# A change to a kernel

A Trainium2 kernel in raw Bass. Each change is traced through the code before it is run; then its result is given, and at the end why.

## The inputs

From the reference program:

~~~python
D_MODEL = 1024
BATCH = 1
SEQ = 512
DEPTH = 1
CHUNK = 64
EPS = 1e-6
A_HEADS = 8
A_KV_HEADS = 2
A_HEAD_DIM = 64
A_GROUP = A_HEADS // A_KV_HEADS
A_WINDOW = 128
A_WINDOW_CHUNKS = A_WINDOW // CHUNK
REL_BUCKETS = 32
REL_MAX_DIST = 128
B_HEADS = 4
B_KEY_DIM = 128
B_VAL_DIM = 128
B_CONV = 4
B_CONV_CH = 2 * B_HEADS * B_KEY_DIM + B_HEADS * B_VAL_DIM
MEM_LEN = 256
X_HEADS = 4
X_HEAD_DIM = 128
N_GROUPS = 4
EXPERTS_PER_GROUP = 8
N_EXPERTS = N_GROUPS * EXPERTS_PER_GROUP
TOP_K_IN_GROUP = 2
D_EXPERT = 256
IN_SIZES = (A_HEADS * A_HEAD_DIM, A_KV_HEADS * A_HEAD_DIM, A_KV_HEADS * A_HEAD_DIM,
            B_HEADS * B_KEY_DIM, B_HEADS * B_KEY_DIM, B_HEADS * B_VAL_DIM, B_HEADS * B_VAL_DIM,
            B_HEADS, B_HEADS, D_MODEL, D_MODEL)
IN_COLS = sum(IN_SIZES)
kernel_name = "hybrid_swa_gdn_hmoe_block"
~~~

The reference program's inputs, by name, type and shape:

~~~text
x: float32 [1, 512, 1024]
mem: float32 [1, 256, 1024]
rel_bias_table: float32 [32, 8]
norm_mix_g: float32 [1, 1024]
w_in: float32 [1, 1024, 4872]
a_sink: float32 [1, 8]
b_conv_w: float32 [1, 4, 1536]
b_A_log: float32 [1, 4]
b_dt_bias: float32 [1, 4]
b_norm_g: float32 [1, 128]
w_up_a: float32 [1, 512, 1024]
w_up_b: float32 [1, 512, 1024]
w_out: float32 [1, 1024, 1024]
norm_x_g: float32 [1, 1024]
norm_mem_g: float32 [1, 1024]
w_cq: float32 [1, 1024, 512]
w_ck: float32 [1, 1024, 512]
w_cv: float32 [1, 1024, 512]
w_co: float32 [1, 512, 1024]
norm_ffn_g: float32 [1, 1024]
w_group_router: float32 [1, 1024, 4]
b_group_router: float32 [1, 4]
w_expert_router: float32 [1, 1024, 32]
b_expert_router: float32 [1, 32]
w_exp_gate: float32 [1, 32, 1024, 256]
w_exp_up: float32 [1, 32, 1024, 256]
w_exp_down: float32 [1, 32, 256, 1024]
norm_final_g: float32 [1024]
~~~

## The kernel

This version passes the check below. Parts that the changes do not touch are left out, as marked.

~~~python
import itertools
from contextlib import ExitStack
import numpy as np
import concourse.bass as bass
from concourse import mybir
F32 = mybir.dt.float32
F32R = mybir.dt.float32r
I32 = mybir.dt.int32
ALU = mybir.AluOpType
ACT = mybir.ActivationFunctionType
AX = mybir.AxisListType.X
P = 128
T = 512
NT = T // P
D = 1024
KD = D // P
EPS = 1e-6
A_HEADS, A_DIM, WIN = 8, 64, 64
A_KEYS = 3 * WIN
BIAS_W = 192
B_HEADS = 4
X_HEADS = 4
MEM = 256
NM = MEM // P
BUCKETS = 32
EXPERTS, GROUPS, PER_GROUP, FE = 32, 4, 8, 256
CAP = 64
ROUNDS = T // CAP
ROUND_SLOTS = CAP * EXPERTS
SLOTS = T * EXPERTS
PAD_DEST = 1 << 20
PAD = 4096
U32 = mybir.dt.uint32
RT_SLOT = KD * 36 + 36
LEVELS = [1, 2, 4, 8, 16, 32, 64]
BANKS = 8
TURN = 32
RING = 3
CHUNK_W = 2048
UNROLL = 6
EW = 2 * KD * FE + 2 * D
TURNS, REST = divmod(EXPERTS, UNROLL)
DEEP = 3
LAG = 4
BIG = 1e30
C_AQ, C_AK, C_BQ, C_BZ, C_AB, C_GA, C_GB = 0, 512, 768, 2304, 2816, 2824, 3848
K_ID, K_INCL, K_STRICT, K_ONES, K_M1T, K_LEVEL = 0, 1, 2, 3, 4, 5
K_COLS = (K_LEVEL + len(LEVELS)) * P
K_IOTA = K_COLS
K_GIOTA = K_IOTA + EXPERTS
K_BUCKET = K_GIOTA + GROUPS
K_SUM = K_BUCKET + BIAS_W
K_SLOT = K_SUM + 8
K_DEST = K_SLOT + CAP
K_HALF = K_DEST + 2 * NT
K_ALL = K_HALF + 1
# ... lines 57 to 85 left out
def pieces_after(job):
    k = job[0]
    if k in ("tA", "tk", "tAT", "tv"):
        return 1
    if k in ("P", "PX") and job[1] % 2:
        return 1 if job[2] < 5 else 2
    return 2 if k in ("u", "S") or job == ("w", 1) else 0
# ... lines 93 to 103 left out
    def chunk_pair(a, b):
        out = []
        for kind in ("G", "kk", "qk", "tA", "tk", "tAT", "tv"):
            out += [(kind, a), (kind, b)]
        for n in range(1, len(LEVELS)):
            out += [("P", a, n), ("P", b, n)]
            for c in (a, b):
                out.append(("PX", c, n))
        out += [("w", c) for c in (a, b) if c]
        for c in (a, b):
            out += [("u", c)] + [("o1", c)] * (c > 0) + [("S", c)] * (c < NT - 1) + [("o2", c)]
        return out
# ... lines 116 to 119 left out
        for _ in range(pieces_after(job)):
# ... lines 121 to 129 left out
    for half in range(2):
# ... lines 131 to 147 left out
SOFTMAX_AT = {("gb", 1): 0, ("sc", 2, 0): 1, ("sc", 3, 0): 2, ("gb", 5): 3}
ON_ACT = {"o2", "tAT", "w", "u", "ty", "ga", "gb", "pt", "pv", "aq", "ak", "av", "cq", "xs", "xp"}
def split(job):
    return job[0] in ("conv", "z", "ak", "aq", "gp", "ga", "gb", "ua", "ub", "wo", "cq", "co")
def low_in_place(c):
    return c[0] in ("ua", "ub") or c == ("wo", 0) or (c[0] == "w_in" and (c[1] < C_BQ or c[1] >= C_GA))
def emptied_by(job):
    if job[0] == "gp":
        return None
    return "act" if job[0] in ON_ACT or job[:2] == ("hT", "ffn") else "dve"
# ... lines 158 to 184 left out
def program(nc, x, mem, rel_bias_table, norm_mix_g, w_in, a_sink, b_conv_w, b_A_log, b_dt_bias, b_norm_g,
# ... lines 186 to 208 left out
    place = {c: n for n, c in enumerate(chunks)}
# ... lines 210 to 221 left out
    def before_part(m):
        return split_chunks[m - 2] if m >= 2 else None
# ... lines 224 to 233 left out
    bias_rows = nc.dram_tensor("bias_rows", (A_HEADS, WIN, BIAS_W), F32, kind="Internal").ap()
    h_rows = nc.dram_tensor("h_rows", (T, D), F32, kind="Internal").ap()
    slot_dest = nc.dram_tensor("slot_dest", (SLOTS, 1), I32, kind="Internal").ap()
    y_half = nc.dram_tensor("y_half", (2 * 2 * T, D // 2), F32, kind="Internal").ap()
    with ExitStack() as ctx:
        def sb(name, shape, dt=F32):
            return ctx.enter_context(nc.sbuf_tensor(name, shape, dt))
        def sem(name):
            return ctx.enter_context(nc.semaphore(name))
        bank = ctx.enter_context(nc.psum_tensor("bank", [P, BANKS, 512], F32))
        xres = sb("xres", [P, NT, D])
        with nc.sbuf_tensor("y_hi", [P, KD, T], F32R) as y_hi:
            pass
        hT = sb("hT", [P, KD, T])
        rows = sb("rows", [P, 2, D])
        with nc.sbuf_tensor("ring_low", [P, RING, CHUNK_W], F32R) as ring_low:
            pass
        ring = sb("ring", [P, RING, CHUNK_W])
        cst = sb("cst", [P, K_SLOT])
        ids = sb("ids", [P, 2 * NT], I32)
        TINY = 984
# ... lines 255 to 257 left out
        with nc.sbuf_tensor("arena", [P, arena_words], F32) as arena:
# ... lines 259 to 264 left out
        def cutter(buf, limit, start=0):
            top = [start] if buf is not tiny else tiny_at
            def cut(words, pattern=None, **kw):
                a = buf[:, top[0]:top[0] + words]
                top[0] += words
                assert top[0] <= limit, top[0]
                return a.rearrange(pattern, **kw) if pattern else a
            return cut
# ... lines 273 to 313 left out
        gain_out = arena[:, arena_words - D:arena_words]
# ... lines 315 to 330 left out
        table = cut(A_HEADS)
        squares, var, rstd, newton = cut(20), cut(32), cut(32), cut(32)
        xstat = tiny[:, tiny_at[0]:tiny_at[0] + 16 * NT]
        th16 = [cut(16) for _ in range(14)]
        (sp_m, sp_n, g_tok, beta, g_cum, g_last, gam, e_last, e_kd, s_bk, s_bgk, s_kd, s_bv, s_q) = th16
        rk16, neg_a, o_scale, one, neg_half = cut(16), cut(B_HEADS), cut(16), cut(1), cut(1)
        ss_qk = cut(32)
        stat2, sums2, o_stat = cut(48, "p (b n) -> p b n", b=2), cut(2 * A_HEADS, "p (b n) -> p b n", b=2), cut(16)
# ... lines 339 to 347 left out
        top_e, sel_e = cut(NT * 8, "p (t n) -> p t n", t=NT), cut(2 * NT, "p (t j) -> p t j", t=NT)
        oh = [cut(128, "p (t e) -> p t e", t=NT) for _ in range(3)]
        before = cut(160, "p (t e) -> p t e", t=NT + 1)
        wgt = [cut(4), cut(4)]
        pos_f = [cut(4), cut(4)]
        slot_f = [cut(4), cut(4)]
        slot_i = [cut(4).bitcast(I32), cut(4).bitcast(I32)]
        most_f, most_i = cut(1), cut(1).bitcast(I32)
        idx_all = cut(EXPERTS).bitcast(I32)
        idx = [cut(1).bitcast(I32) for _ in range(UNROLL)]
        cut = cutter(cst, K_COLS, K_M1T * P)
        at_slot = [cut(NT * CAP, "p (t s) -> p t s", t=NT) for _ in range(2)]
        dest_of = [cut(NT * EXPERTS, "p (t e) -> p t e", t=NT) for _ in range(2)]
        junk_e = cut(EXPERTS)
        y_all = cut(EXPERTS).bitcast(I32)
        y_idx = [cut(1).bitcast(I32) for _ in range(UNROLL)]
        vec_rows = rt[:, 832:832 + P]
        bias_f = rt[:, 640:640 + BIAS_W]
        def const(k):
            return cst[:, k * P:(k + 1) * P]
        ident = const(K_ID)
        def over_heads(m):
            return m.rearrange("p (o l) -> p o l", o=1).to_broadcast([P, B_HEADS, P])
        def per_head(s, c, n=P):
            return s[:, 4 * c:4 * c + 4].rearrange("p (h o) -> p h o", o=1).to_broadcast([P, B_HEADS, n])
        x_in = [sem(f"x_in{t}") for t in range(NT)]
        first_in = sem("first_in")
        small_in, late_in = sem("small_in"), sem("late_in")
        lead_in, lead_hi, diag_ready = sem("lead_in"), sem("lead_hi"), sem("diag_ready")
        mem_in = sem("mem_in")
        gains_in = sem("gains_in")
        chunk_in = [sem(f"chunk_in{i}") for i in range(RING)]
        w_hi, w_lo = sem("w_hi"), sem("w_lo")
# ... lines 381 to 384 left out
        emptied = {"act": sem("emptied_act"), "dve": sem("emptied_dve")}
        squared = sem("squared")
        rstd_ready = sem("rstd_ready")
        rows_ready = sem("rows_ready")
# ... lines 389 to 409 left out
        merged_ready = sem("merged_ready")
        res_ready = sem("res_ready")
        grp_ready, grp_exp = sem("grp_ready"), sem("grp_exp")
        before_ready = sem("before_ready")
        oh_ready, slots_ready = sem("oh_ready"), sem("slots_ready")
        listed, list_ready, idx_ready = sem("listed"), sem("list_ready"), sem("idx_ready")
        w_rt_ready, ffn_rstd, dest_ready = sem("w_rt_ready"), sem("ffn_rstd"), sem("dest_ready")
        w_loaded = [sem(f"w_loaded{b}") for b in range(UNROLL)]
        idx_set, gathering, turning, loading = sem("idx_set"), sem("gathering"), sem("turning"), sem("loading")
        gathered = [sem(f"gathered{b}") for b in range(UNROLL)]
        turned, turned_sb = sem("turned"), sem("turned_sb")
        gu_done, gth_ready, hid_ready = sem("gu_done"), sem("gth_ready"), sem("hid_ready")
        hidT_done, hidT_ready, down_done, y_sb = sem("hidT_done"), sem("hidT_ready"), sem("down_done"), sem("y_sb")
        y_out = [sem(f"y_out{b}") for b in range(DEEP)]
        putting = sem("putting")
        put_set, y_in = sem("put_set"), [sem(f"y_in{t}") for t in range(NT)]
        more_w, more_idx_in, more_idx, more_gathered = sem("more_w"), sem("more_idx_in"), sem("more_idx"), sem("more_gathered")
        more_turned, more_turned_sb, more_gu, more_gth = sem("more_turned"), sem("more_turned_sb"), sem("more_gu"), sem("more_gth")
        more_gated, more_hid, more_hidT, more_hidT_sb = sem("more_gated"), sem("more_hid"), sem("more_hidT"), sem("more_hidT_sb")
        more_down, more_y, more_out = sem("more_down"), sem("more_y"), sem("more_out")
        fin_ready, out_done = sem("fin_ready"), sem("out_done")
        scale_ready, scaled, early_fin = sem("scale_ready"), sem("scaled"), sem("early_fin")
        step = {k: sem("step_" + k) for k in ("act", "dve", "pool")}
        def steps(eng, own):
            counted = {}
            def count(s):
                counted[s.name] = counted.get(s.name, 0) + 1
                return counted[s.name]
            def mark(ins, s=own):
                ins.then_inc(s, 1)
                count(s)
            def after(ins, s=own):
                ins.then_inc(s, 1)
                eng.wait_ge(s, count(s))
            def tell(s):
                eng.sem_inc(s, 1)
                count(s)
            return after, mark, tell, counted
        def job_done(eng, job):
            eng.wait_ge(done, at[job] + 1)
        def job_empty(eng, job):
            eng.wait_ge(emptied[emptied_by(job)], nth[job])
        def chunk(c):
            return ring[:, place[c] % RING, :]
        def chunk_free(eng, c):
            if c in part_of and not low_in_place(c):
                eng.wait_ge(w_lo, part_of[c] + 1)
            else:
                job_done(eng, last_use[c])
        def parts_free(eng, m):
            if before_part(m):
                job_done(eng, last_use[before_part(m)])
        def split_columns(c):
            return slice(0, P) if c == ("w_in", C_AK) else slice(0, 256)
        def high_of_chunk(c):
            return w_high[:, part_of[c] % 2, :]
        def interleaved(c):
            return c[0] == "w_in" and c[1] < C_AK
        def landed(c):
            same = chunks[place[c] % RING:place[c] + 1:RING]
            return 16 * sum(4 if interleaved(one) else 2 for one in same)
        def low_of_chunk(c):
            return ring_low[:, place[c] % RING, :] if low_in_place(c) else w_low[:, part_of[c] % 2, :]
        def by_row(tile):
            return tile.rearrange("p (k c) -> p k c", c=256)
        def bank_of(job):
            return bank[:, bank_index[job], :]
        def columns(tile, n, odd):
            b = LEVELS[n]
            return tile.rearrange("p h (m two b) -> p h m two b", two=2, b=b)[:, :, :, int(odd), :]
        def half_bank(o, n):
            return o[:, 0:B_HEADS * P // 2].rearrange("p (h m b) -> p h m b", h=B_HEADS, b=LEVELS[n])
        def zs_of(job):
            _, n, tp = job
            return zs[:, 2 * tp:2 * tp + 2, 2 * n:2 * n + 2, :].rearrange("p t h d -> p t (h d)")
        def scores_of(t):
            n = A_KEYS if t else P
            return xres_flat[:, A_HEADS * A_KEYS * (t % 2):][:, 0:A_HEADS * n].rearrange("p (h k) -> p h k", h=A_HEADS)
        def per_a_head(t, i, n):
            return stat2[:, t % 2, 8 * i:8 * i + 8].rearrange("p (h o) -> p h o", o=1).to_broadcast([P, A_HEADS, n])
        NORM_TILES = {"mix": 0, "mem": NT, "x": NT + NM}
        HALF = P // 2
        def vector(v):
            return v.rearrange("(k p) -> k p", p=P)
        def everywhere(v, n):
            return v.to_broadcast([P, n])
        first = [
            (cst[:, 0:P], consts[:, 0:P]), (vec_rows[0:KD, :], vector(norm_mix_g[0])),
            (vec_rows[KD:2 * KD, :], vector(norm_x_g[0])), (vec_rows[2 * KD:3 * KD, :], vector(norm_mem_g[0])),
            (vec_rows[3 * KD:3 * KD + 48, :], b_conv_w[0].rearrange("w (i p) -> (w i) p", p=P)),
            (vec_rows[3 * KD + 48:4 * KD + 48, :], vector(norm_ffn_g[0])),
        ]
        small = [
            (cst[:, P:], consts[:, P:K_SLOT]), (rt[:, RT_SLOT:RT_SLOT + CAP + 2 * NT + 1], consts[:, K_SLOT:K_ALL]), (table[0:BUCKETS, :], rel_bias_table),
            (sink, everywhere(a_sink, A_HEADS)), (a_log, everywhere(b_A_log, B_HEADS)),
            (dt_b, everywhere(b_dt_bias, B_HEADS)), (gain_b, everywhere(b_norm_g, P)),
            (w_ab[:, :, 0:8], w_in[0, :, C_AB:C_AB + 8].rearrange("(k p) c -> p k c", p=P)),
        ]
        late = [
            (w_rt[:, :, 0:GROUPS], w_group_router[0].rearrange("(k p) c -> p k c", p=P)),
            (w_rt[:, :, GROUPS:36], w_expert_router[0].rearrange("(k p) c -> p k c", p=P)),
            (b_grp, everywhere(b_group_router, GROUPS)), (b_exp, everywhere(b_expert_router, EXPERTS)),
            (gain_e, norm_ffn_g[0].rearrange("(p k) -> p k", k=KD)),
            (ids[:, :], dest_ids), (slot_dest.rearrange("(p n) o -> p (n o)", p=P), pad_list),
        ]
        FIRST, SMALL, LATE = 16 * len(first), 16 * len(small), 16 * len(late)
        def y_total(b):
            return 16 * len(range(b, EXPERTS, DEEP))
        MORE = (ROUNDS - 1) * EXPERTS
        def rounds(eng):
            with eng.Fori(1, ROUNDS, 1) as r:
                with eng.Fori(0, EXPERTS, 1) as e:
                    yield r, e, r * EXPERTS + e - EXPERTS
        block = ctx.enter_context(nc.Block())
        def chunk_source(c, lo):
            kind, c0 = c
            if kind == "ua":
                return w_up_a[0, 4 * lo:4 * lo + 256, c0:c0 + 512].rearrange("(k p) c -> p k c", p=HALF)
            w, width = {"w_in": (w_in, 256), "ub": (w_up_b, 512), "wo": (w_out, 256), "ck": (w_ck, 256),
                        "cv": (w_cv, 256), "cq": (w_cq, 256), "co": (w_co, 512)}[kind]
            return w[0, :, c0:c0 + width].rearrange("(k p) c -> p k c", p=P)[lo:lo + HALF]
        def expert_parts(b):
            w = arena[:, b * EW:(b + 1) * EW] if b < UNROLL - 1 else ring[:, :, :].rearrange("p r w -> p (r w)")
            return [w[:, 0:KD * FE].rearrange("p (k f) -> p k f", k=KD),
                    w[:, KD * FE:2 * KD * FE].rearrange("p (k f) -> p k f", k=KD),
                    w[:, 2 * KD * FE:EW].rearrange("p (k n) -> p k n", k=2)]
        def expert_sources(e):
            pick = bass.ds(e, 1) if not isinstance(e, int) else slice(e, e + 1)
            return [w_exp_gate[0, pick].rearrange("o (p k) f -> (o p) k f", k=KD),
                    w_exp_up[0, pick].rearrange("o (p k) f -> (o p) k f", k=KD),
                    w_exp_down[0, pick].rearrange("o (k p) n -> (o p) k n", p=P)]
        @block.sync
        def _(sp):
            for t in range(NT):
                sp.dma_start(xres[:, t, :], x[0, t * P:(t + 1) * P, :]).then_inc(x_in[t], 16)
            def load_part(b, i):
                sp.dma_start(expert_parts(b)[i], expert_sources(b)[i]).then_inc(w_loaded[b], 16)
            for n, c in enumerate(chunks):
# ... lines 548 to 570 left out
                if n == place[("ub", 512)]:
                    job_done(sp, ("pt", NT - 1, 3))
                    for t in range(NT):
                        sp.dma_start(xres[:, t, :], x[0, t * P:(t + 1) * P, :]).then_inc(x_in[t], 16)
                if n == place[("wo", 768)]:
                    sp.wait_ge(merged_ready, KD)
# ... lines 577 to 595 left out
            for i in range(3):
                load_part(4, i)
            sp.dma_start(gain_out, norm_final_g.rearrange("(o d) -> o d", o=1).to_broadcast([P, D])).then_inc(gains_in, 16)
            def load_expert(i, b):
                parts, sources = expert_parts(b), expert_sources(i * UNROLL + b)
                sp.wait_ge(w_loaded[(b - 2) % UNROLL], i * 48 + (48 if b >= 2 else 0))
                sp.sem_inc(loading, 1)
                sp.wait_ge(gu_done, i * UNROLL + (b + 1 - UNROLL))
                for n in range(2):
                    sp.dma_start(parts[n], sources[n]).then_inc(w_loaded[b], 16)
                sp.wait_ge(down_done, i * UNROLL + (b + 1 - UNROLL))
                sp.dma_start(parts[2], sources[2]).then_inc(w_loaded[b], 16)
# ... lines 608 to 614 left out
                sp.wait_ge(down_done, EXPERTS)
                sp.wait_ge(listed, 16 * 2 * NT)
                for r, e, n in rounds(sp):
                    sp.wait_ge(more_down, n + 1)
                    for lo in (0, CAP):
                        sp.dma_start(y_all[lo:lo + CAP, :], slot_dest.rearrange("(s e) o -> s (e o)", e=EXPERTS)[bass.ds(r * CAP, CAP), :]).then_inc(more_idx_in, 16)
                    for part, src in zip(expert_parts(UNROLL - 1), expert_sources(e)):
                        sp.dma_start(part, src).then_inc(more_w, 16)
                sp.wait_ge(more_out, 16 * MORE)
            for b in range(DEEP):
                sp.wait_ge(y_out[b], y_total(b))
            y_of_tile = y_half.rearrange("(j t p h) c -> t p j (h c)", j=2, t=NT, h=2)
            for t in range(NT):
                for j in range(2):
                    sp.dma_start(arena[:, (2 * t + j) * D:(2 * t + j + 1) * D], y_of_tile[t, :, j, :]).then_inc(y_in[t], 16)
            for t in range(NT):
                sp.wait_ge(*((early_fin, t + 1) if t < 2 else (fin_ready, t - 1)))
                sp.dma_start(out[0, t * P:(t + 1) * P, :], xres[:, t, :]).then_inc(out_done, 16)
            sp.wait_ge(out_done, 16 * NT)
        @block.gpsimd
        def _(pool):
            after, _, _, _ = steps(pool, step["pool"])
            after(pool.memset(w_ab[:, :, 8:32], 0.0), ab_clear)
            after(pool.memset(neg_half, -0.5))
            def low_part(m):
                c = split_chunks[m]
                if not low_in_place(c):
                    parts_free(pool, m)
                pool.wait_ge(chunk_in[place[c] % RING], landed(c))
                pool.wait_ge(w_hi, m + 1)
                low, full, high = [by_row(tile)[:, :, split_columns(c)] for tile in (low_of_chunk(c), chunk(c), high_of_chunk(c).bitcast(F32))]
                after(pool.tensor_tensor(low, full, high, ALU.subtract), w_lo)
            def low_of_hT(phase, t):
                pool.wait_ge(h_hi_ready[phase], 2 * t + 2)
                s = (slice(0, P), slice(4, KD), slice(t * P, (t + 1) * P))
                after(pool.tensor_tensor(h_lo[s], hT[s], h_hi[s].bitcast(F32), ALU.subtract), pool_lo_ready[phase])
            lead = chunk(split_chunks[0])
            for half, ready in enumerate((lead_hi, w_hi)):
                s = slice(half * CHUNK_W // 2, (half + 1) * CHUNK_W // 2)
                pool.wait_ge(ready, 1)
                after(pool.tensor_tensor(w_low[:, 0, s], lead[:, s], w_high[:, 0, s].bitcast(F32), ALU.subtract), w_lo if half else step["pool"])
            for t in range(NT):
                low_of_hT("mix", t)
            job_done(pool, ("hT", "mix", NT - 1, 1))
            for job in jobs:
# ... lines 660 to 662 left out
                if job == ("z", 0, 0):
                    pool.wait_ge(squared, NT)
                    after(pool.memset(bias[:, :, :], -BIG), bias_clear)
                    pool.wait_ge(small_in, SMALL)
# ... lines 667 to 701 left out
                if k == "co" and c == 1:
                    n = 10 + job[1]
                    v, y, y2 = var[:, n:n + 1], rstd[:, n:n + 1], newton[:, n:n + 1]
                    pool.wait_ge(squared, n + 1)
                    after(pool.tensor_scalar(v, squares[:, n:n + 1], 1.0 / D, EPS, ALU.mult, ALU.add))
                    after(pool.tensor_tensor(y, v, neg_half, ALU.pow))
# ... lines 708 to 724 left out
            def column(table, rows_of, i, b):
                e = i * UNROLL + b
                return table[rows_of, e:e + 1] if isinstance(i, int) else table[rows_of, bass.ds(e, 1)]
            def gather(i, b):
                if not isinstance(i, int) or i * UNROLL + b >= DEEP:
                    pool.wait_ge(turned, i * UNROLL + (b + 1 - DEEP))
                pool.tensor_copy(idx[b][0:CAP, :], column(idx_all, slice(0, CAP), i, b)).then_inc(idx_set, 1)
                pool.wait_ge(idx_set, i * UNROLL + b + 1)
                pool.sem_inc(gathering, 1)
                pool.indirect_dma_start(out=xg[:, b % DEEP, :], out_offset=None, in_=h_rows,
                                        in_offset=bass.IndirectOffsetOnAxis(ap=idx[b][0:CAP, :], axis=0),
                                        bounds_check=last_row, oob_is_err=False).then_inc(gathered[b], 16)
            def scatter(at_y, y, s):
                pool.indirect_dma_start(out=y_half, out_offset=bass.IndirectOffsetOnAxis(ap=at_y, axis=0),
                                        in_=ysb[:, y, :], in_offset=None, bounds_check=last_half, oob_is_err=False).then_inc(s, 16)
            def put(i, b):
                e1 = i * UNROLL + (b + 1)
                pool.tensor_copy(y_idx[b], column(y_all, slice(0, P), i, b)).then_inc(put_set, 1)
                pool.wait_ge(put_set, e1)
                pool.wait_ge(y_sb, e1 + 2)
                pool.sem_inc(putting, 1)
                scatter(y_idx[b], b % DEEP, y_out[b % DEEP])
# ... lines 747 to 763 left out
            with pool.If(most > CAP):
# ... lines 765 to 769 left out
                for r, e, n in rounds(pool):
# ... lines 771 to 779 left out
                    pool.wait_ge(more_idx, n * 5 + 4)
                    pool.sem_inc(gathering, 1)
                    pool.tensor_tensor(idx[0][0:CAP, :], y_idx[1][0:CAP, :], idx[1][0:CAP, :], ALU.subtract).then_inc(more_idx, 1)
                    pool.wait_ge(more_idx, n * 5 + 5)
                    pool.sem_inc(gathering, 1)
                    pool.indirect_dma_start(out=xg[:, 0, :], out_offset=None, in_=h_rows,
                                            in_offset=bass.IndirectOffsetOnAxis(ap=idx[0][0:CAP, :], axis=0),
                                            bounds_check=last_row, oob_is_err=False).then_inc(more_gathered, 16)
                    pool.wait_ge(more_y, n + 2)
                    pool.sem_inc(gathering, 1)
                    scatter(y_idx[0], 0, more_out)
                    pool.wait_ge(more_out, n * 16 + 16)
            for t in range(2):
                pool.wait_ge(scaled, t + 1)
                pool.wait_ge(gains_in, 16)
                after(pool.tensor_tensor(xres[:, t, :], xres[:, t, :], gain_out, ALU.mult), early_fin)
        @block.tensor
        def _(pe):
            def chunk_here(c):
                pe.wait_ge(chunk_in[place[c] % RING], landed(c))
            def sums(o, pairs):
                for n, (l, r) in enumerate(pairs):
                    ins = pe.matmul(o, l, r, start=(n == 0), stop=(n == len(pairs) - 1))
                return ins
            def split_sums(o, pairs, count=None, place=0):
                count = count or len(pairs)
                for n, ((l_hi, l_lo), (r_hi, r_lo)) in enumerate(pairs, place):
                    pe.matmul(o, l_hi, r_hi, start=(n == 0), stop=False)
                    pe.matmul(o, l_hi, r_lo, start=False, stop=False)
                    ins = pe.matmul(o, l_lo, r_hi, start=False, stop=(n == count - 1))
                return ins
            def w_parts(c, kk, lo, n, k=KD):
                start = kk * (CHUNK_W // k) + lo
                return [part[:, start:start + n] for part in (high_of_chunk(c), low_of_chunk(c))]
            def y_parts(kk):
                return y_hi[:, kk, :], y_lo[:, kk, :]
            def h_parts(kk, columns=slice(0, T)):
                return h_hi[:, kk, columns], h_lo[:, kk, columns]
            def wide(c, k=KD):
                return chunk(c).rearrange("p (k c) -> p k c", k=k)
# ... lines 820 to 1013 left out
                        def merged_parts(kk):
                            if (q, tp, i) == (0, 0, 0):
                                pe.wait_ge(h_lo_ready["m"], kk + 1)
                            return h_parts(kk, slice(t * P, (t + 1) * P))
# ... lines 1018 to 1096 left out
            def turn(b, s):
                pe.sem_inc(turning, 1)
                for kk in range(KD):
                    src = xg[:, b % DEEP, :].rearrange("p (d k) -> p k d", k=KD)[:, kk, :]
                    ins = pe.transpose(bank[:, 0, CAP * kk:CAP * kk + CAP], src, ident[0:CAP, 0:CAP])
                ins.then_inc(s, 1)
            def turn_rows(i, b):
                pe.wait_ge(gathered[b], 16 * i + 16)
                turn(b, turned)
            def gate_up(b, x, s):
                gate, up, _ = expert_parts(b)
                for kk in range(KD):
                    for half in range(2):
                        for n, w in enumerate((gate, up)):
                            ins = pe.matmul(bank[CAP * half:CAP * half + CAP, 1, P * n:P * n + P], xgT[:, x, kk, :],
                                            w[:, kk, P * half:P * half + P], start=(kk == 0 and n == 0), stop=(kk == KD - 1),
                                            skip_group_check=True)
                ins.then_inc(s, 1)
            def down_rows(b, o, s):
                down = expert_parts(b)[2]
                for kk in range(2):
                    for half in range(2):
                        ins = pe.matmul(bank[CAP * half:CAP * half + CAP, o, :], hidT[:, CAP * kk:CAP * kk + CAP],
                                        down[:, kk, 512 * half:512 * half + 512], start=(kk == 0), stop=(kk == 1))
                ins.then_inc(s, 1)
            def expert(i, b, turn_next):
                e1 = i * UNROLL + b + 1
                pe.wait_ge(w_loaded[b], 48 * i + 48)
                pe.wait_ge(turned_sb, e1)
                gate_up(b, b % 2, gu_done)
                turn_next()
                pe.wait_ge(hid_ready, e1)
                pe.transpose(bank[:, 2, 0:P], hid, ident).then_inc(hidT_done, 1)
                pe.wait_ge(hidT_ready, e1)
                pe.wait_ge(y_sb, e1)
                down_rows(b, 4 + b % 2, down_done)
            turn_rows(0, 0)
            with pe.Fori(0, TURNS, 1) as i:
                for b in range(UNROLL):
                    expert(i, b, lambda: turn_rows(i + (b + 1) // UNROLL, (b + 1) % UNROLL))
            for b in range(REST):
                expert(TURNS, b, lambda: turn_rows(TURNS, b + 1) if b + 1 < REST else None)
            most = pe.value_load(most_i[0:1, :], min_val=0, max_val=T)
            with pe.If(most > CAP):
                pe.sem_inc(more_down, 1)
                pe.wait_ge(y_sb, EXPERTS + 2)
                for r, e, n in rounds(pe):
                    pe.wait_ge(more_gathered, n * 16 + 16)
                    turn(0, more_turned)
                    pe.wait_ge(more_w, n * 48 + 48)
                    pe.wait_ge(more_turned_sb, n + 1)
                    gate_up(UNROLL - 1, 0, more_gu)
                    pe.wait_ge(more_hid, n + 1)
                    pe.transpose(bank[:, 2, 0:P], hid, ident).then_inc(more_hidT, 1)
                    pe.wait_ge(more_hidT_sb, n + 1)
                    pe.wait_ge(more_y, n + 1)
                    down_rows(UNROLL - 1, 4, more_down)
        @block.scalar
        def _(act):
            after, _, _, _ = steps(act, step["act"])
            def copy(o, i, s, scale=1.0):
                after(nc.scalar.activation(o, i, ACT.Copy, scale=scale), s)
            for dst, src in first:
                act.dma_start(dst, src).then_inc(first_in, 16)
            def high_part(m):
                c = split_chunks[m]
                parts_free(act, m)
                act.wait_ge(chunk_in[place[c] % RING], landed(c))
                copy(*(by_row(tile)[:, :, split_columns(c)] for tile in (high_of_chunk(c), chunk(c))), w_hi)
            def high_of_hT(phase, t):
                for q in range(2):
                    job_empty(act, ("hT", phase, t, q))
                    copy(h_hi[:, 4 * q:4 * q + 4, t * P:(t + 1) * P], hT[:, 4 * q:4 * q + 4, t * P:(t + 1) * P], h_hi_ready[phase])
            def norm_rows(phase, tiles, source):
                base = NORM_TILES[phase]
                for t in range(tiles) if phase != "x" else []:
                    dst = rows[:, t % 2, :] if phase != "mem" else o_flat
                    if phase == "mix":
                        act.wait_ge(x_in[t], 16)
                    after(nc.scalar.activation(dst, source(t), ACT.Square, accum_out=squares[:, base + t:base + t + 1]), squared)
                if phase == "mix":
                    lead = chunk(split_chunks[0])
                    for half, (landed, n, ready) in enumerate(((lead_in, 16, lead_hi), (chunk_in[0], 32, w_hi))):
                        s = slice(half * CHUNK_W // 2, (half + 1) * CHUNK_W // 2)
                        act.wait_ge(landed, n)
                        copy(w_high[:, 0, s], lead[:, s], ready)
# ... lines 1183 to 1197 left out
            for n, job in enumerate(jobs):
# ... lines 1199 to 1212 left out
                if k == "bias":
                    act.wait_ge(biasf_ready, 1)
                    act.dma_start(bias_rows, bias_f[0:A_HEADS, :].rearrange("p (o c) -> p o c", o=1).to_broadcast([A_HEADS, WIN, BIAS_W])).then_inc(bias_out, 16)
                if job == ("conv", 8):
                    act.wait_ge(bias_out, 16)
# ... lines 1218 to 1341 left out
            def act_experts(i, count):
                for b in range(count):
                    e1, y = i * UNROLL + b + 1, b % DEEP
                    act.wait_ge(gu_done, e1)
                    nc.scalar.activation(gate_th, bank[:, 1, 0:P], ACT.Tanh, scale=0.5).then_inc(gth_ready, 1)
                    act.wait_ge(down_done, e1)
                    if not isinstance(i, int) or i * UNROLL + b >= DEEP:
                        act.wait_ge(y_out[y], i * (16 * UNROLL // DEEP) + 16 * (b // DEEP))
                    nc.scalar.activation(ysb[:, y, :], bank[:, 4 + b % 2, :], ACT.Copy).then_inc(y_sb, 1)
            for b in range(2):
                act.wait_ge(hrow_out[b], 16 * NT // 2)
# ... lines 1353 to 1356 left out
            most = act.value_load(most_i[0:1, :], min_val=0, max_val=T)
            with act.If(most > CAP):
                act.sem_inc(more_y, 1)
                for b in range(DEEP):
                    act.wait_ge(y_out[b], y_total(b))
                for r, e, n in rounds(act):
                    act.wait_ge(more_gu, n + 1)
                    nc.scalar.activation(gate_th, bank[:, 1, 0:P], ACT.Tanh, scale=0.5).then_inc(more_gth, 1)
                    act.wait_ge(more_down, n + 2)
                    nc.scalar.activation(ysb[:, 0, :], bank[:, 4, :], ACT.Copy).then_inc(more_y, 1)
            for b in range(DEEP):
                act.wait_ge(y_out[b], y_total(b))
            for t in range(NT):
                act.wait_ge(res_ready, 1 + t)
                after(nc.scalar.activation(rows[:, t % 2, :], xres[:, t, :], ACT.Square, accum_out=squares[:, 14 + t:15 + t]), squared)
                if t == 2:
                    act.wait_ge(scale_ready, 1)
                    for n in range(2):
                        after(nc.scalar.activation(xres[:, n, :], xres[:, n, :], ACT.Copy, scale=rstd[:, 14 + n:15 + n]), scaled)
        @block.vector
        def _(dve):
            after, mark, tell, counted = steps(dve, step["dve"])
            tt, ts, stt = nc.vector.tensor_tensor, nc.vector.tensor_scalar, nc.vector.scalar_tensor_tensor
            e = emptied["dve"]
            def rsqrt(o, v, n, s=None):
                tmp = newton[:, 0:n]
                after(ts(o.bitcast(I32), v.bitcast(I32), 1, None, ALU.arith_shift_right))
                after(ts(o.bitcast(I32), o.bitcast(I32), -1.0, 1597463007.0, ALU.mult, ALU.add))
                for i in range(3):
                    after(tt(tmp, o, o, ALU.mult))
                    after(stt(out=tmp, in0=tmp, scalar=-0.5, in1=v, op0=ALU.mult, op1=ALU.mult))
                    after(stt(out=o, in0=tmp, scalar=1.5, in1=o, op0=ALU.add, op1=ALU.mult), (s if i == 2 else None) or step["dve"])
            def rms(base, n, s=None):
                dve.wait_ge(squared, base + n)
                after(ts(var[:, 0:n], squares[:, base:base + n], 1.0 / D, EPS, ALU.mult, ALU.add))
                rsqrt(rstd[:, base:base + n], var[:, 0:n], n, s)
            after(nc.vector.memset(one, 1.0))
            for t in range(0, NT, 2):
                rms(t, 2)
                if t == 0:
                    dve.wait_ge(first_in, FIRST)
                for tile in (t, t + 1):
                    after(ts(diag[:, tile], ident, rstd[:, tile:tile + 1], None, ALU.mult), diag_ready)
            def tap(i, s):
                n = 3 * KD + 12 * (3 - s) + i
                return cols[:, n:n + 1]
            def silu(i):
                dve.wait_ge(th_ready, i + 1)
                after(stt(out=qkv[:, i, :], in0=conv_th[:, i % 2, :], scalar=1.0, in1=conv_y[:, i % 2, :], op0=ALU.add, op1=ALU.mult), silu_ready)
            def low_of_hT(phase, t):
                dve.wait_ge(h_hi_ready[phase], 2 * t + 1)
                s = (slice(0, P), slice(0, 4), slice(t * P, (t + 1) * P))
                after(tt(h_lo[s], hT[s], h_hi[s].bitcast(F32), ALU.subtract), h_lo_ready[phase])
            for job in jobs:
# ... lines 1411 to 1651 left out
                if k == "pos":
                    for j in range(2):
                        after(stt(out=junk_e, in0=oh[j][:, c, :], scalar=1.0, in1=o[:, 0:EXPERTS], op0=ALU.mult, op1=ALU.mult, accum_out=pos_f[j][:, c:c + 1]))
                    tell(e)
                    for j in range(2):
                        after(ts(at_slot[j][:, c, :], slot_iota, pos_f[j][:, c:c + 1], None, ALU.is_equal), list_ready if j else step["dve"])
                if k == "ls":
                    after(ts(junk_e[0:CAP, :], o[0:CAP, 0:EXPERTS], float(T - PAD), -float(T), ALU.is_ge, ALU.mult))
                    after(stt(out=idx_all[0:CAP, :], in0=o[0:CAP, 0:EXPERTS], scalar=float(PAD), in1=junk_e[0:CAP, :], op0=ALU.add, op1=ALU.add), idx_ready)
                    after(ts(y_all, o[:, 0:EXPERTS], 2.0, half_id, ALU.mult, ALU.add), idx_ready)
                    tell(e)
                    bc = lambda a, n: a.rearrange("p (t o) -> p t o", o=1).to_broadcast([P, NT, n])
                    largest = top_e[:, :, 0]
                    after(nc.vector.tensor_reduce(r6, l_g[:, :, 0:GROUPS], AX, ALU.max))
                    after(tt(g1[:, :, :], l_g[:, :, 0:GROUPS], bc(r6, GROUPS), ALU.subtract), grp_ready)
                    after(tt(r4, top_e[:, :, 1], largest, ALU.subtract), grp_ready)
                    for j in range(2):
                        after(stt(out=slot_f[j], in0=pos_f[j], scalar=float(EXPERTS), in1=sel_e[:, :, j], op0=ALU.mult, op1=ALU.add))
                        after(nc.vector.tensor_copy(slot_i[j], slot_f[j]), slots_ready)
                if k == "most":
                    after(nc.vector.tensor_reduce(most_f, o[:, 0:EXPERTS], AX, ALU.max))
                    after(nc.vector.tensor_copy(most_i, most_f))
                    tell(e)
                    dve.wait_ge(grp_exp, 2)
                    after(nc.vector.tensor_reduce(r5, g1[:, :, :], AX, ALU.add))
                    after(ts(r6, r4, 1.0, None, ALU.add))
                    after(tt(r5, r5, r6, ALU.mult))
                    after(nc.vector.reciprocal(wgt[0], r5))
                    after(tt(wgt[1], wgt[0], r4, ALU.mult))
            gain_slots = gain_e.rearrange("p (k o) -> p k o", o=1).to_broadcast([P, KD, CAP])
            def dve_experts(i, count):
                for b in range(count):
                    e1 = i * UNROLL + b + 1
                    dve.wait_ge(turned, e1)
                    tt(xgT[:, b % 2, :, :], bank[:, 0, :].rearrange("p (k s) -> p k s", k=KD), gain_slots, ALU.mult).then_inc(turned_sb, 1)
                    dve.wait_ge(gth_ready, e1)
                    nc.vector.scalar_tensor_tensor(out=gated, in0=gate_th, scalar=1.0, in1=bank[:, 1, 0:P], op0=ALU.add, op1=ALU.mult).then_inc(step["dve"], 1)
                    dve.wait_ge(step["dve"], e1 + counted[step["dve"].name])
                    nc.vector.scalar_tensor_tensor(out=hid, in0=gated, scalar=0.5, in1=bank[:, 1, P:2 * P], op0=ALU.mult, op1=ALU.mult).then_inc(hid_ready, 1)
                    dve.wait_ge(hidT_done, e1)
                    nc.vector.tensor_copy(hidT, bank[:, 2, 0:P]).then_inc(hidT_ready, 1)
            with dve.Fori(0, TURNS, 1) as i:
                dve_experts(i, UNROLL)
            dve_experts(TURNS, REST)
            counted[step["dve"].name] += EXPERTS
            most = dve.value_load(most_i[0:1, :], min_val=0, max_val=T)
            with dve.If(most > CAP):
                for r, e, n in rounds(dve):
                    dve.wait_ge(more_turned, n + 1)
                    tt(xgT[:, 0, :, :], bank[:, 0, :].rearrange("p (k s) -> p k s", k=KD), gain_slots, ALU.mult).then_inc(more_turned_sb, 1)
                    dve.wait_ge(more_gth, n + 1)
                    nc.vector.scalar_tensor_tensor(out=gated, in0=gate_th, scalar=1.0, in1=bank[:, 1, 0:P], op0=ALU.add, op1=ALU.mult).then_inc(more_gated, 1)
                    dve.wait_ge(more_gated, n + 1)
                    nc.vector.scalar_tensor_tensor(out=hid, in0=gated, scalar=0.5, in1=bank[:, 1, P:2 * P], op0=ALU.mult, op1=ALU.mult).then_inc(more_hid, 1)
                    dve.wait_ge(more_hidT, n + 1)
                    nc.vector.tensor_copy(hidT, bank[:, 2, 0:P]).then_inc(more_hidT_sb, 1)
            dve.wait_ge(gains_in, 16)
            def add(t):
                for j in range(2):
                    dve.wait_ge(y_in[t], 32)
                    ins = stt(out=xres[:, t, :], in0=arena[:, (2 * t + j) * D:(2 * t + j + 1) * D], scalar=wgt[j][:, t:t + 1], in1=xres[:, t, :], op0=ALU.mult, op1=ALU.add)
                    after(ins, res_ready if j else step["dve"])
            for t in range(2):
                add(t)
            add(2)
            rms(14, 2, scale_ready)
            add(3)
            rms(16, 2)
            for t in (2, 3):
                after(stt(out=xres[:, t, :], in0=xres[:, t, :], scalar=rstd[:, 14 + t:15 + t], in1=gain_out, op0=ALU.mult, op1=ALU.mult), fin_ready)
_INS = ['x', 'mem', 'rel_bias_table', 'norm_mix_g', 'w_in', 'a_sink', 'b_conv_w', 'b_A_log', 'b_dt_bias', 'b_norm_g', 'w_up_a', 'w_up_b', 'w_out', 'norm_x_g', 'norm_mem_g', 'w_cq', 'w_ck', 'w_cv', 'w_co', 'norm_ffn_g', 'w_group_router', 'b_group_router', 'w_expert_router', 'b_expert_router', 'w_exp_gate', 'w_exp_up', 'w_exp_down', 'norm_final_g']
def kernel(**inputs):
    import concourse.bacc as bacc
    from concourse.bass_utils import run_bass_kernel_spmd
    nc = bacc.Bacc("TRN2", target_bir_lowering=False, num_devices=1)
    named = [(n, np.ascontiguousarray(inputs[n])) for n in _INS]
    named += list(zip(("consts", "dest_ids", "pad_list"), constants()))
    arrays, args = {}, []
    for name, a in named:
        arrays[f"in_{name}"] = a
        args.append(nc.dram_tensor(f"in_{name}", a.shape, mybir.dt.from_np(a.dtype), kind="ExternalInput").ap())
    args.append(nc.dram_tensor("result", (1, T, D), F32, kind="ExternalOutput").ap())
    program(nc, *args)
    r = run_bass_kernel_spmd(nc, [arrays], core_ids=[0])
    return r.results[0]["result"]
~~~

## The check

Each version is built for the chip and then run in the instruction-level simulator with its race detector on. The run must end, and the outputs must be finite and agree with the reference within bounds. A version can fail by a data race, a semaphore race, a deadlock, NaN or inf, wrong values, a read of memory that it has not written, or a refusal by the build. The simulator fills memory that was never written with NaN and refuses most reads of bytes that still belong to an earlier tile.

## Change 1, to the kernel above

~~~diff
--- before.py
+++ after.py
@@ -357,6 +357,7 @@
         idx = [cut(1).bitcast(I32) for _ in range(UNROLL)]
         cut = cutter(cst, K_COLS, K_M1T * P)
         at_slot = [cut(NT * CAP, "p (t s) -> p t s", t=NT) for _ in range(2)]
+        y_weight = [one.rearrange("p t s -> p (t s)").rearrange("p (t l) -> p t l", t=2) for one in at_slot]
         dest_of = [cut(NT * EXPERTS, "p (t e) -> p t e", t=NT) for _ in range(2)]
         junk_e = cut(EXPERTS)
         y_all = cut(EXPERTS).bitcast(I32)
@@ -422,13 +423,14 @@
         hidT_done, hidT_ready, down_done, y_sb = sem("hidT_done"), sem("hidT_ready"), sem("down_done"), sem("y_sb")
         y_out = [sem(f"y_out{b}") for b in range(DEEP)]
         putting = sem("putting")
-        put_set, y_in = sem("put_set"), [sem(f"y_in{t}") for t in range(NT)]
+        put_set, y_in = sem("put_set"), [[sem(f"y_in{t}_{j}") for j in range(2)] for t in range(NT)]
         more_w, more_idx_in, more_idx, more_gathered = sem("more_w"), sem("more_idx_in"), sem("more_idx"), sem("more_gathered")
         more_turned, more_turned_sb, more_gu, more_gth = sem("more_turned"), sem("more_turned_sb"), sem("more_gu"), sem("more_gth")
         more_gated, more_hid, more_hidT, more_hidT_sb = sem("more_gated"), sem("more_hid"), sem("more_hidT"), sem("more_hidT_sb")
         more_down, more_y, more_out = sem("more_down"), sem("more_y"), sem("more_out")
         fin_ready, out_done = sem("fin_ready"), sem("out_done")
-        scale_ready, scaled, early_fin = sem("scale_ready"), sem("scaled"), sem("early_fin")
+        weights_ready, summed = sem("weights_ready"), sem("summed")
+        var_ready, root_ready = sem("var_ready"), sem("root_ready")
         step = {k: sem("step_" + k) for k in ("act", "dve", "pool")}
         def steps(eng, own):
             counted = {}
@@ -513,6 +515,12 @@
             (ids[:, :], dest_ids), (slot_dest.rearrange("(p n) o -> p (n o)", p=P), pad_list),
         ]
         FIRST, SMALL, LATE = 16 * len(first), 16 * len(small), 16 * len(late)
+        LAST_ORDER = (2, 0, 3, 1)
+        def y_rows(t, j):
+            return arena[:, (2 * t + j) * D:(2 * t + j + 1) * D]
+        def sum_banks(t):
+            first = 6 if t == 2 else 0
+            return bank[:, first:first + 2, :]
         def y_total(b):
             return 16 * len(range(b, EXPERTS, DEEP))
         MORE = (ROUNDS - 1) * EXPERTS
@@ -624,11 +632,11 @@
             for b in range(DEEP):
                 sp.wait_ge(y_out[b], y_total(b))
             y_of_tile = y_half.rearrange("(j t p h) c -> t p j (h c)", j=2, t=NT, h=2)
-            for t in range(NT):
+            for t in LAST_ORDER:
                 for j in range(2):
-                    sp.dma_start(arena[:, (2 * t + j) * D:(2 * t + j + 1) * D], y_of_tile[t, :, j, :]).then_inc(y_in[t], 16)
-            for t in range(NT):
-                sp.wait_ge(*((early_fin, t + 1) if t < 2 else (fin_ready, t - 1)))
+                    sp.dma_start(y_rows(t, j), y_of_tile[t, :, j, :]).then_inc(y_in[t][j], 16)
+            for n, t in enumerate(LAST_ORDER):
+                sp.wait_ge(fin_ready, n + 1)
                 sp.dma_start(out[0, t * P:(t + 1) * P, :], xres[:, t, :]).then_inc(out_done, 16)
             sp.wait_ge(out_done, 16 * NT)
         @block.gpsimd
@@ -789,10 +797,6 @@
                     pool.sem_inc(gathering, 1)
                     scatter(y_idx[0], 0, more_out)
                     pool.wait_ge(more_out, n * 16 + 16)
-            for t in range(2):
-                pool.wait_ge(scaled, t + 1)
-                pool.wait_ge(gains_in, 16)
-                after(pool.tensor_tensor(xres[:, t, :], xres[:, t, :], gain_out, ALU.mult), early_fin)
         @block.tensor
         def _(pe):
             def chunk_here(c):
@@ -1151,6 +1155,18 @@
                     pe.wait_ge(more_hidT_sb, n + 1)
                     pe.wait_ge(more_y, n + 1)
                     down_rows(UNROLL - 1, 4, more_down)
+            pe.wait_ge(weights_ready, 1)
+            for t in (2, 3):
+                for half in range(2):
+                    pe.matmul(sum_banks(t)[:, half, :], ident, xres[:, t, 512 * half:512 * half + 512], start=True, stop=False)
+            for _ in range(4):
+                pe.matmul(bank[:, 3, :], ident, cst[:, 0:512], start=True, stop=True)
+            for t in (2, 3):
+                for j in range(2):
+                    pe.wait_ge(y_in[t][j], 16)
+                    for half in range(2):
+                        ins = pe.matmul(sum_banks(t)[:, half, :], y_weight[j][:, t - 2, :], y_rows(t, j)[:, 512 * half:512 * half + 512], start=False, stop=(j == 1))
+                ins.then_inc(summed, 1)
         @block.scalar
         def _(act):
             after, _, _, _ = steps(act, step["act"])
@@ -1366,13 +1382,11 @@
                     nc.scalar.activation(ysb[:, 0, :], bank[:, 4, :], ACT.Copy).then_inc(more_y, 1)
             for b in range(DEEP):
                 act.wait_ge(y_out[b], y_total(b))
-            for t in range(NT):
-                act.wait_ge(res_ready, 1 + t)
-                after(nc.scalar.activation(rows[:, t % 2, :], xres[:, t, :], ACT.Square, accum_out=squares[:, 14 + t:15 + t]), squared)
-                if t == 2:
-                    act.wait_ge(scale_ready, 1)
-                    for n in range(2):
-                        after(nc.scalar.activation(xres[:, n, :], xres[:, n, :], ACT.Copy, scale=rstd[:, 14 + n:15 + n]), scaled)
+            for n, t in enumerate(LAST_ORDER):
+                act.wait_ge(*((summed, t - 1) if t >= 2 else (res_ready, t + 1)))
+                source = sum_banks(t) if t >= 2 else xres[:, t, :].rearrange("p (h c) -> p h c", h=2)
+                junk = rows[:, n % 2, :].rearrange("p (h c) -> p h c", h=2)
+                after(nc.scalar.activation(junk, source, ACT.Square, accum_out=squares[:, 14 + n:15 + n]), squared)
         @block.vector
         def _(dve):
             after, mark, tell, counted = steps(dve, step["dve"])
@@ -1678,6 +1692,9 @@
                     after(tt(r5, r5, r6, ALU.mult))
                     after(nc.vector.reciprocal(wgt[0], r5))
                     after(tt(wgt[1], wgt[0], r4, ALU.mult))
+                    for j, t in itertools.product(range(2), (2, 3)):
+                        ins = ts(y_weight[j][:, t - 2, :], ident, wgt[j][:, t:t + 1], None, ALU.mult)
+                        after(ins, weights_ready if (j, t) == (1, 3) else step["dve"])
             gain_slots = gain_e.rearrange("p (k o) -> p k o", o=1).to_broadcast([P, KD, CAP])
             def dve_experts(i, count):
                 for b in range(count):
@@ -1708,17 +1725,27 @@
             dve.wait_ge(gains_in, 16)
             def add(t):
                 for j in range(2):
-                    dve.wait_ge(y_in[t], 32)
-                    ins = stt(out=xres[:, t, :], in0=arena[:, (2 * t + j) * D:(2 * t + j + 1) * D], scalar=wgt[j][:, t:t + 1], in1=xres[:, t, :], op0=ALU.mult, op1=ALU.add)
+                    dve.wait_ge(y_in[t][j], 16)
+                    ins = stt(out=xres[:, t, :], in0=y_rows(t, j), scalar=wgt[j][:, t:t + 1], in1=xres[:, t, :], op0=ALU.mult, op1=ALU.add)
                     after(ins, res_ready if j else step["dve"])
-            for t in range(2):
-                add(t)
-            add(2)
-            rms(14, 2, scale_ready)
-            add(3)
-            rms(16, 2)
-            for t in (2, 3):
-                after(stt(out=xres[:, t, :], in0=xres[:, t, :], scalar=rstd[:, 14 + t:15 + t], in1=gain_out, op0=ALU.mult, op1=ALU.mult), fin_ready)
+            def finish(a, b):
+                n = slice(14 + a, 14 + b)
+                v, y, y2 = var[:, a:b], rstd[:, n], newton[:, a:b]
+                dve.wait_ge(squared, 14 + b)
+                after(ts(v, squares[:, n], 1.0 / D, EPS, ALU.mult, ALU.add), var_ready)
+                dve.wait_ge(root_ready, b // 2)
+                after(tt(y2, y, y, ALU.mult))
+                after(stt(out=y2, in0=y2, scalar=-0.5, in1=v, op0=ALU.mult, op1=ALU.mult))
+                after(stt(out=y, in0=y2, scalar=1.5, in1=y, op0=ALU.add, op1=ALU.mult))
+                for place in range(a, b):
+                    t = LAST_ORDER[place]
+                    halves = lambda tile: tile.rearrange("p (h c) -> p h c", h=2)
+                    source = sum_banks(t) if t >= 2 else halves(xres[:, t, :])
+                    after(stt(out=halves(xres[:, t, :]), in0=source, scalar=rstd[:, 14 + place:15 + place], in1=halves(gain_out), op0=ALU.mult, op1=ALU.mult), fin_ready)
+            add(0)
+            finish(0, 2)
+            add(1)
+            finish(2, 4)
 _INS = ['x', 'mem', 'rel_bias_table', 'norm_mix_g', 'w_in', 'a_sink', 'b_conv_w', 'b_A_log', 'b_dt_bias', 'b_norm_g', 'w_up_a', 'w_up_b', 'w_out', 'norm_x_g', 'norm_mem_g', 'w_cq', 'w_ck', 'w_cv', 'w_co', 'norm_ffn_g', 'w_group_router', 'b_group_router', 'w_expert_router', 'b_expert_router', 'w_exp_gate', 'w_exp_up', 'w_exp_down', 'norm_final_g']
 def kernel(**inputs):
     import concourse.bacc as bacc
~~~

### Trace

1. Hunks in the diff's order.
   - Adds `y_weight`, a [P, 2, 128] view over each `at_slot` tile (4 x 64 = 256 words in `cst`).
   - `y_in` becomes one semaphore per (t, j). `scale_ready`, `scaled` and `early_fin` go. `weights_ready`, `summed`, `var_ready` and `root_ready` come.
   - Adds `LAST_ORDER` (2, 0, 3, 1), `y_rows`, and `sum_banks`: banks 6-7 for t=2, banks 0-1 for t=3.
   - SP loads y and stores the output in `LAST_ORDER`, on `fin_ready` n+1.
   - Pool loses its final loop (waits on `scaled` and `gains_in`, multiply, `early_fin`).
   - PE gains identity sums of `xres` tiles 2 and 3, four matmuls into bank 3, weighted sums, and `summed`.
   - ACT squares tiles in the new order, from PSUM for t >= 2.
   - DVE builds `y_weight` in job "most".
   - The DVE tail becomes `add(0)`, `finish(0, 2)`, `add(1)`, `finish(2, 4)`.

2. Does the `y_weight` view build? `one` is the comprehension's own variable. "p t s -> p (t s)" gives 256 columns and t=2 splits them into 2 x 128. The slice `[:, t - 2, :]` is [P, 128], the same shape as `ident`. All operands are F32 in SBUF, and the [P,1] scalar `wgt[j][:, t:t+1]` is F32. Legal.

3. Are the `at_slot` bytes still in use when "most" overwrites them? They are written in job "pos" and feed the lists consumed by "ls". On DVE, "ls" raises `grp_ready`, and "most" waits `grp_exp` 2, the exponentials of those inputs, so "most" follows "ls". The "ls" branch reads that job's bank, whose result needs the matmuls over `at_slot`. Its wait for the job is in left-out lines. Nothing printed contradicts the order.
   `wgt[1]` is written under `after` before the loop, so the weights read finished values. The pairs run (0,2), (0,3), (1,2), (1,3); the last raises `weights_ready` to 1, and each earlier one is waited for through `step["dve"]`.
   Is the later counting in `dve_experts` disturbed? It adds `counted[...]` read at build time, which includes the three extra steps. It agrees.

4. PE tail, first trip: `pe.wait_ge(weights_ready, 1)` is met. The t=2 matmuls write banks 6 and 7, each [128, 512] F32, exactly one bank. The t=3 matmuls write banks 0 and 1. Who last read those?
   - Bank 0 was read by DVE into `xgT`, and PE waited `turned_sb` 32 in the last expert.
   - Bank 1 was read by ACT's Tanh and by DVE's two products. DVE waited `gth_ready` before the first, and PE waited `hid_ready` 32. Closed.
   - If the extra rounds ran, PE waited `more_turned_sb` and `more_hid` in the same places.
   - Banks 6, 7 and 3 belong to jobs. PE has passed `y_sb` 32, which ACT raises in `act_experts`, behind its job loop. `hid_ready` likewise stands behind DVE's job loop. Banks 4 and 5, possibly still being copied by ACT, are not touched.

5. Are the matmul inputs written? `xres` tiles 2 and 3 hold the residual, whose final writes lie in left-out job code ahead of DVE's and ACT's expert loops. `cst[:, 0:512]` holds four loaded constants, and the overlays start at `K_M1T * P` = 512, so nothing overlaps. `y_rows(2, 0)` is arena words 4096-5119, loaded under `y_in[2][0]`, reaching 16 from one DMA. Each pair has its own semaphore, so a wait for 16 has one possible source.

6. Accumulation: `start=True` covers a whole bank on the four quadrants, and the later matmuls use `start=False` over the same columns. The PSUM skill page says `first_mm` clears only the bank it writes, so the bank 3 matmuls between do not disturb banks 0, 1, 6 and 7. The last matmul for t=2 raises `summed` to 1, for t=3 to 2.

7. ACT: n=0, t=2 waits `summed` 1. n=1, t=0 waits `res_ready` 1. n=2, t=3 waits `summed` 2. n=3, t=1 waits `res_ready` 2. `squares` columns 14 to 17 are filled in place order, and `squared` goes 14 to 18. The source [P, 2, 512] matches the junk view, and ScalarE may read PSUM. Can n=2 depend on DVE's `finish`? No, so ACT progresses as far as `add(1)` is needed.

8. DVE tail, first trip. `add(0)` waits `y_in[0][0]` and `y_in[0][1]`, updates `xres[:, 0]`, and raises `res_ready` to 1. `finish(0, 2)`: `dve.wait_ge(squared, 16)` is met by the two squares. The variance goes into `var[:, 0:2]` and raises `var_ready` to 1, on which `after` waits. Then `dve.wait_ge(root_ready, b // 2)` asks for `root_ready` >= 1.
   Who raises `root_ready`? DVE does not: its `after` calls in this change name `var_ready`, `fin_ready`, `res_ready`, `weights_ready` or the default step. PE's additions raise only `summed`. ACT's raise `squared`. SP's raise `y_in` and `out_done`. Pool's hunk only removes lines; nothing there waits `var_ready` or computes a power into `rstd[:, 14:16]`.
   Could a left-out line do it? The name is created by this change, and left-out lines are unchanged code from a version without it. No increment exists.

9. Consequence: DVE stops at 0 against 1. `fin_ready` never rises, so SP stops at `sp.wait_ge(fin_ready, 1)`. `add(1)` never runs, so ACT stops at `res_ready` 2. Had the wait passed, `tt(y2, y, y, ...)` would read `rstd[:, 14:16]`, which no printed line now writes; the wait comes first.

10. Remaining places. DVE's final product takes one PSUM input (`sum_banks`) and one SBUF input (`gain_out`), which is legal, and DVE waited `gains_in` itself. The names `place` and `first` are local in their functions. No build fault shows.

11. Weighing: the unraised `root_ready` stops DVE on every schedule. No race or refusal is seen before it; the unseen order of `at_slot` reads is only a weak possibility. The forecast is a hang in `finish(0, 2)`.

Verdict before the run: it deadlocks (chance of passing: 2 in 100).

### Result

The version deadlocked.

~~~text
DeadlockException: Deadlock detected!
simulate(): machine quiescent with 12 timeline(s) still parked — deadlock:
  The program has branches, so an instruction said to be still to come may never run.
  Core 0: DVE is stuck at I-7800 (TensorTensor, kernel.py:1737): root_ready (Sem246) is 0 and must be >= 1. Nothing found on this core adds to it.
  Core 0: PE is stuck at I-7839 (EventSemaphore, just after kernel.py:1168): barrier_Pool_Activation_PE_DVE_SP_release (Sem97) is 0 and must be >= 1. PL I-7846 (EventSemaphore) would add 4, but comes 1 instruction after I-7845, where PL is stuck.
  Core 0: SP is stuck at I-388 (DMACopy, kernel.py:640): fin_ready (Sem241) is 0 and must be >= 1. DVE I-7806 (TensorScalarPtr, kernel.py:1744) would add 1, but comes 3 instructions after I-7800, where DVE is stuck; 3 more inst
~~~

## Trying a fix

Step 8 found this fault: DVE at kernel.py:1737 needs `root_ready` (Sem246) at 1, and nothing adds to it. SP's stop on `fin_ready` (Sem241) is step 9's consequence. Pool must supply the missing powers in `rstd[:, 14:18]` and announce them; PE merely waits at the final barrier.

~~~diff
--- before.py
+++ after.py
@@ -798,4 +798,7 @@
                     scatter(y_idx[0], 0, more_out)
                     pool.wait_ge(more_out, n * 16 + 16)
+            for n in range(NT):
+                pool.wait_ge(var_ready, n // 2 + 1)
+                after(pool.tensor_tensor(rstd[:, 14 + n:15 + n], var[:, n:n + 1], neg_half, ALU.pow), root_ready)
         @block.tensor
         def _(pe):
@@ -1734,5 +1737,5 @@
                 dve.wait_ge(squared, 14 + b)
                 after(ts(v, squares[:, n], 1.0 / D, EPS, ALU.mult, ALU.add), var_ready)
-                dve.wait_ge(root_ready, b // 2)
+                dve.wait_ge(root_ready, b)
                 after(tt(y2, y, y, ALU.mult))
                 after(stt(out=y2, in0=y2, scalar=-0.5, in1=v, op0=ALU.mult, op1=ALU.mult))
~~~

Pool waits for `var_ready` 1 and 2, fills two `rstd` columns for each, and raises `root_ready` once per column. DVE's waits for 2 and 4 therefore cover every value that it refines. The column form repeats Pool's printed power. The remaining risk is a fault hidden behind the stop, as in DVE's final products, `add(1)` or the output stores. Those places look sound. Chance of passing: 88 in 100.

The patched version passed the check.

The pass confirms the cause: the patch cures the fault, supplying both the missing roots and their signal, and gives up no part of the change. It was not run on a chip. One word is too strong: "Pool must supply the missing powers" states a choice, since nothing printed ties them to Pool. Rewriting `b // 2` as `b` is needed only because Pool signals per column. No other place shows the slip.

## Why change 1 failed

A wait for at least a count needs increments that reach it, from any engine or DMA, and a value needs a write before its first read. Before the change, `rms` computed each root on DVE itself, so no other engine was needed. A chip would be harmed too: the debugging page of the Trainium skill lists an unsatisfiable semaphore wait as a cause of hangs (not run).

The trace in hindsight. The forecast was right, and step 8 decided it by following `finish(0, 2)` to its wait and searching each engine for an increment. Step 9's chain agrees with the message for DVE and for SP; ACT's place at `res_ready` 2 is not among the printed lines of the message. One remark in step 9 is too wide: it says that no printed line now writes `rstd[:, 14:16]`, but `finish` itself writes it with `out=y`. What was missing is a write before the first read, and the forecast does not depend on it. Steps 3, 4 and 5 rested partly on left-out job code, for the last reads of `at_slot`, the job banks and the residual writes. The patched version keeps those lines and passed, so the simulator had no objection to them; that settles nothing about a chip.

To carry over. When a change adds a semaphore together with a wait on it, find the increments that reach the awaited count and the instructions that write any data it guards, especially where the same diff removes an engine's whole tail loop.
